# A change to a kernel

A Trainium2 kernel in raw Bass. Each change is traced through the code before it is run; then its result is given, and at the end why.

## The inputs

From the reference program:

~~~python
D_MODEL = 1024
BATCH = 1
SEQ = 1024
DEPTH = 2
DEC_BATCH = 8
DEC_SEQ = 8
PAST_LEN = 1024
PAGE_SIZE = 128
HEAD_DIM = 64
A_HEADS = 16
A_KV_HEADS = 4
A_GROUP = A_HEADS // A_KV_HEADS
A_WINDOW = 128
A_Q_W = A_HEADS * HEAD_DIM
A_KV_W = A_KV_HEADS * HEAD_DIM
A_QKV_WIDTH = A_Q_W + 2 * A_KV_W
B_SLOTS = 8
B_PATTERNS = ((128, 1), (512, 4), (2048, 16))
B_N_GROUPS = len(B_PATTERNS)
B_HEADS = B_N_GROUPS * B_SLOTS
B_MAX_WINDOW = max(w for w, _ in B_PATTERNS)
D_FF = -(-8 * D_MODEL // (3 * 256)) * 256
N_A_LAYERS = DEPTH // 2
N_B_LAYERS = DEPTH - N_A_LAYERS
BLOCK = 128
EPS = 1e-6
NEG = -1e30
kernel_name = 'yoco_swa_sink_dilated_decode_step'
_drawn_inputs = setup_inputs
def setup_inputs(seed: int = 0) -> dict:
    key = jax.random.key(seed)
    ks = jax.random.split(key, 18)
    wa = min(A_WINDOW, PAST_LEN)
    wb = min(B_MAX_WINDOW, PAST_LEN)
    def nrm(k, shape, scale=1.0):
        return scale * jax.random.normal(k, shape, jnp.float32)
    return {
        'x_prompt': nrm(ks[0], (BATCH, SEQ, D_MODEL)),
        'x_sample': nrm(ks[1], (DEC_BATCH, DEC_SEQ, D_MODEL)),
        'cache_a_k': nrm(ks[2], (N_A_LAYERS, DEC_BATCH, wa, A_KV_HEADS, HEAD_DIM)),
        'cache_a_v': nrm(ks[3], (N_A_LAYERS, DEC_BATCH, wa, A_KV_HEADS, HEAD_DIM)),
        'cache_b_k': nrm(ks[4], (DEC_BATCH, wb, B_SLOTS, HEAD_DIM)),
        'cache_b_v': nrm(ks[5], (DEC_BATCH, wb, B_SLOTS, HEAD_DIM)),
        'g_attn': 1.0 + nrm(ks[6], (DEPTH, D_MODEL), 0.05),
        'g_ffn': 1.0 + nrm(ks[7], (DEPTH, D_MODEL), 0.05),
        'w_qkv_a': nrm(ks[8], (N_A_LAYERS, D_MODEL, A_QKV_WIDTH), D_MODEL ** -0.5),
        'sinks_a': nrm(ks[9], (N_A_LAYERS, A_HEADS), 0.5),
        'w_o_a': nrm(ks[10], (N_A_LAYERS, A_Q_W, D_MODEL), A_Q_W ** -0.5),
        'g_kv': 1.0 + nrm(ks[11], (D_MODEL,), 0.05),
        'w_kv_s': nrm(ks[12], (D_MODEL, 2 * B_SLOTS * HEAD_DIM), D_MODEL ** -0.5),
        'w_q_b': nrm(ks[13], (N_B_LAYERS, D_MODEL, B_HEADS * HEAD_DIM), D_MODEL ** -0.5),
        'w_o_b': nrm(ks[14], (N_B_LAYERS, B_SLOTS * HEAD_DIM, D_MODEL), (B_SLOTS * HEAD_DIM) ** -0.5),
        'w_gate_up': nrm(ks[15], (DEPTH, D_MODEL, 2 * D_FF), D_MODEL ** -0.5),
        'w_down': nrm(ks[16], (DEPTH, D_FF, D_MODEL), D_FF ** -0.5),
        'g_final': 1.0 + nrm(ks[17], (D_MODEL,), 0.05),
    }
def setup_inputs(seed=0):
    import zlib
    import numpy as np
    out = dict(_drawn_inputs(seed))
    spreads = {}
    factors = {}
    for name, (base, spread) in spreads.items():
        noise = np.random.default_rng([zlib.crc32(name.encode()), seed]).standard_normal(out[name].shape)
        drawn = base * np.exp(spread * noise) if base else spread * noise
        out[name] = __import__('jax').numpy.asarray(drawn.astype(out[name].dtype))
    for name, factor in factors.items():
        out[name] = (out[name] * factor).astype(out[name].dtype)
    return out
~~~

## The kernel

This version passes the check below. Parts that the changes do not touch are left out, as marked.

~~~python
import numpy as np
import concourse.bass as bass
from concourse import mybir
from concourse.alu_op_type import AluOpType as ALU
F32 = mybir.dt.float32
F32R = mybir.dt.float32r
ACT = mybir.ActivationFunctionType
P = 128
DM = 1024
SEQ = 1024
NEWB, NEWT = 8, 8
NEW = NEWB * NEWT
TOK = SEQ + NEW
KT = DM // P
# ... lines 15 to 20 left out
FT = DFF // P
# ... lines 22 to 35 left out
NB = FT + QP * len(CK)
# ... lines 37 to 41 left out
def phases():
    return [("kA", 2, KT), ("vA", 2, KT), ("qA", 8, KT), ("oA", 8, KT),
            ("kB", 4, KT), ("vB", 4, KT), ("qB", 12, KT), ("oB", 8, 4)]
class Plan:
    def __init__(self):
        self.first, self.groups, self.count, self.depth, self.order = {}, {}, {}, {}, []
        self.scaled = {}
        s = g = z = 0
        for name, n, nk in phases():
            self.first[name], self.groups[name], self.count[name], self.depth[name] = s, g, n, nk
# ... lines 52 to 56 left out
    def end(self, name):
        return self.first[name] + self.count[name]
    def next(self, name):
        at = self.order.index(name) + 1
        return self.order[at] if at < len(self.order) else None
    def next_depth(self, name):
        return self.depth.get(self.next(name))
PLAN = Plan()
# ... lines 65 to 70 left out
def operand_blocks():
    x, r, s = (lambda *n: [("X", i) for i in n]), (lambda *n: [("R", i) for i in n]), (lambda *n: [("S", i) for i in n])
    first = [(e, k) for e in range(E7) for k in range(3)]
# ... lines 74 to 79 left out
    out = [(0, e, k, h) for (e, k), h in zip(first, home0)] + [(1, e, k, h) for (e, k), h in zip(second, home1)]
    return out + [(2, e, k, h) for (e, k), h in zip(third, home2)]
OPERANDS = operand_blocks()
OPERAND_AT = {(c, e, k): i for i, (c, e, k, h) in enumerate(OPERANDS)}
# ... lines 84 to 134 left out
def program(nc, t):
    from contextlib import ExitStack
    ctx = ExitStack()
    with ctx:
# ... lines 139 to 148 left out
        XH = at("XH", [P, KT * TOK + 64], o_xh, F32R)
        XL = at("XL", [P, KT * TOK + 64], o_xl, F32R)
        o_raw, o_wh, o_wl = take(8192), take(8192), take(8192)
        RAW = at("RAW", [P, 2, KT * P], o_raw)
        WH = at("WH", [P, 2, KT * P], o_wh, F32R)
        WL = at("WL", [P, 2, KT * P], o_wl, F32R)
# ... lines 155 to 164 left out
        R = base[0]
# ... lines 166 to 168 left out
        SLH = [at(f"SLH{q}", [P, HP * P], o_slots[q], F32R) for q in range(4)]
        SLL = [at(f"SLL{q}", [P, HP * P], o_slots[q] + 4 * HP * P, F32R) for q in range(4)]
        ROWS = [at(f"ROW{r}", [P, KT * P], o) for r, o in enumerate((o_raw, o_raw + 4096, R + 69632, R + 52224))]
# ... lines 172 to 221 left out
        QBR = at("QBR", [P, 12 * TOK], R, F32R)
        KB = at("KB", [P, 4 * SEQ], R + 52224)
        KNB = at("KNB", [P, 4, NEW], R + 68608)
        VNB = at("VNB", [P, 512], R + 69632)
        VST = at("VST", [P, MT, 512], R)
        WH2 = at("WH2", [P, 2, KT * P], R + 18432, F32R)
        WL2 = at("WL2", [P, 2, KT * P], R + 26624, F32R)
# ... lines 229 to 247 left out
        names = """raw0 raw1 wh wl slab free0 free1 vps vev_act vev_dve const gain pad
# ... lines 249 to 255 left out
            ka0 ka1 kwh kwl turn rows_out copies""".split()
        S = {n: ctx.enter_context(nc.semaphore("s_" + n)) for n in names}
# ... lines 258 to 266 left out
        def loop(eng, lo, hi, body):
            if hi - lo == 1:
                body(lo)
            elif hi > lo:
                with eng.Fori(lo, hi, 1) as i:
                    body(i)
        def groups_done(eng, name):
            for j in range(2):
                eng.wait_ge(S[f"free{j}"], PLAN.groups[name] + PLAN.count[name] // 2)
# ... lines 276 to 299 left out
        T_LAG, V_LAG = 2, 3
# ... lines 301 to 320 left out
                nc.vector.tensor_tensor(q[:, :, 384 * c // r:(384 * c + w) // r], src, rb, ALU.mult)
            nc.vector.tensor_tensor(QB[:, at * TOK + SEQ:(at + 1) * TOK], PS[:, 3 * j + 2, 256:320], RB[:, SEQ:TOK], ALU.mult).then_inc(S[f"free{j}"], 1)
        STEPS = 32
        TR_LAG, PV_LAG_A = 2, 3
        def width_a(U):
            return P if U % 8 == 0 else 256
        def set_a(p):
            return p % 2 if p >= STEPS - 6 else 0
        def free_a(p):
            return max(p - 1, 0) if p >= STEPS - 5 else p
        def bank_a(V):
            return 2 if V % 2 and V // 2 >= STEPS - 6 else 5
# ... lines 333 to 338 stand in the diff
            for m in range(0 if is_act else 1, MT, 2):
                if m == MT - 1:
                    eng.wait_ge(S["slab"], s + 2)
                else:
                    eng.wait_ge(S["vps"], (MT - 1) * which + m + 1)
                if is_act:
                    nc.scalar.activation(dst(m), PS[:, v_bank(which, m), 0:256], ACT.Copy, scale=RST[:, m:m + 1]).then_inc(S["vev_act"], 1)
                else:
                    nc.vector.tensor_scalar(dst(m), PS[:, v_bank(which, m), 0:256], RST[:, m:m + 1], None, ALU.mult).then_inc(S["vev_dve"], 1)
        def item_done(l, y):
            return S["part"], NI * l + y + 1
        def slot_free(l, y):
            if y < 4:
                return S["slab"], PLAN.end(("oA", "oB")[l]) - (y < 2)
# ... lines 353 to 385 left out
        def _(sp):
            def slab(s, j, nk, src):
                if not (isinstance(s, int) and s < 2):
                    sp.wait_ge(S["wh"], s - 1)
                    sp.wait_ge(S["wl"], s - 1)
                sp.dma_start(RAW[:, j, 0:nk * P], src).then_inc(S[f"raw{j}"], 16)
            def slabs(name, w, skip=0, upto=None):
                s0, n, nk = PLAN.first[name], PLAN.count[name], PLAN.depth[name]
                def pair(i):
                    for j in range(2):
                        src = w[2 * i + j] if isinstance(i, int) else w[ds(2 * i + j, 1)].rearrange("a p n -> (a p) n")
                        slab(s0 + 2 * i + j, j, nk, src)
                loop(sp, skip, n // 2 if upto is None else upto, pair)
# ... lines 399 to 427 left out
            def row_free(l, r):
                if r == 0:
                    sp.wait_ge(S["sa_outlo"] if l == 0 else S["sb_ol"], 4 if l == 0 else 16)
                    sp.wait_ge(S["slab"], PLAN.first[("oA", "oB")[l]] + 1)
                if r in (1, 2):
                    sp.wait_ge(S["wl"], PLAN.end(("oA", "oB")[l]) - (r == 1))
# ... lines 434 to 450 left out
            def spill(l, m):
                sp.wait_ge(S[f"free{m % 2}"], PLAN.groups[("oA", "oB")[l]] + m // 2 + 1)
# ... lines 453 to 481 left out
            def load(l, lo, hi):
                for i in range(lo, hi):
# ... lines 484 to 536 left out
            s0 = PLAN.first["kB"]
            sp.wait_ge(S["gwl"], E7 * (NB - 1))
            slab(s0, 0, KT, t["w_kB"][0])
            sp.wait_ge(S["gwl"], E7 * (NB - 1) + 6)
            slab(s0 + 1, 1, KT, t["w_kB"][1])
            slabs("kB", t["w_kB"], 1)
            slabs("vB", t["w_vB"])
            slabs("qB", t["w_qB"])
            sp.wait_ge(S["wl"], PLAN.end("qB"))
            sp.dma_start(TAB[0][:], t["tabB1"]).then_inc(S["tab1"], 16)
            sp.wait_ge(S["slab"], PLAN.end("qB"))
# ... lines 548 to 553 left out
            groups_done(sp, "qB")
# ... lines 555 to 608 left out
        def _(pool):
# ... lines 610 to 613 left out
            def scale(name, gain, lo=0, hi=None):
                s0, n = PLAN.first[name], PLAN.count[name]
                def pair(i):
# ... lines 617 to 622 left out
                loop(pool, lo, n // 2 if hi is None else hi, pair)
            def scale_keys(j, lo):
                w = RAW[:, j, lo * P:(lo + 4) * P].rearrange("p (k n) -> p k n", k=4)
                g = GAIN[:, lo:lo + 4].unsqueeze(2).to_broadcast([P, 4, P])
# ... lines 627 to 635 left out
            def scale_one(name, x, gain):
                s = PLAN.first[name] + x
# ... lines 638 to 641 left out
            groups_done(pool, "kA")
# ... lines 643 to 660 left out
            scale("kB", 2, 0, 1)
            scale("kB", 2, 1)
            scale("vB", 2)
            scale("qB", 3, 0, 1)
            groups_done(pool, "kB")
            pool.dma_start(t["bkT"], KB[:]).then_inc(S["rows_out"], 16)
            pool.dma_start(t["bkN"], KNB[:]).then_inc(S["rows_out"], 16)
# ... lines 668 to 671 left out
            scale("qB", 3, 1)
            groups_done(pool, "qB")
            pool.wait_ge(S["slab"], PLAN.end("qB"))
            nc.gpsimd.memset(SQN[0][:], 0.0).then_inc(S["sb_zero"], 1)
            pool.wait_ge(S["sb_zero"], 1)
            def reorder(x, p):
                r = PATTERNS[1 + x][1]
                nc.gpsimd.tensor_copy(KP[x][:, p * SEQ:(p + 1) * SEQ].rearrange("p (r i) -> p r i", r=r),
                                      KB[:, p * SEQ:(p + 1) * SEQ].rearrange("p (i r) -> p r i", r=r)).then_inc(S["kperm"], 1)
# ... lines 681 to 728 left out
                    add(n // 2, n % 2)
                    pool.wait_ge(S["c_add"], 2 * n + 2)
                if b + 2 < NEWB:
                    pattern_sums(b + 2)
                    pool.wait_ge(S["sb_add"], 5 * b + 15)
        @block.scalar
        def _(act):
            def split_hi(name, x, j, to=WH, after=2):
                s, nk = PLAN.first[name] + x, PLAN.depth[name]
                if after is not None and not (isinstance(s, int) and s < 2):
                    act.wait_ge(S["slab"], s + 1 - after)
                if name[0] == "o":
                    act.wait_ge(S[f"raw{j}"], 16 * raw_count(s, j))
# ... lines 742 to 753 stand in the diff
                            evac(i, j, s0 + 2 * i + j)
                loop(act, 0, n // 2 - 1, pair)
                pair(n // 2 - 1, True)
            def start(name):
                for j in range(2):
                    split_hi(name, j, j)
            def squares(norm, k, j):
                q = KT * norm + k
                if k >= 2 + (norm in (2, 4)):
                    act.wait_ge(S["sqs"], q - 1)
                nc.scalar.activation(square_home(norm, k, j), XT[:, ds(k * TOK, TOK)], ACT.Square).then_inc(S["sq"], 1)
            def high(k):
                nc.scalar.copy(XH[:, ds(k * TOK, TOK)], XT[:, ds(k * TOK, TOK)]).then_inc(S["xh"], 1)
            def roots(norm, columns=False):
                for c, (a, w) in enumerate(CH):
# ... lines 769 to 771 left out
                if columns:
                    act.wait_ge(S["sums"], PLAN_S[norm] + 4)
                    nc.scalar.activation(STD[:, 0:MT], PS[:, 7, 0:MT], ACT.Sqrt, bias=EPSB[:], scale=1.0 / DM).then_inc(S["std"], 1)
            def key_weights(j, lo):
                h = slice(lo * P, (lo + 4) * P)
                if lo == 0:
                    act.wait_ge(S["scaled"], j + 1)
                    nc.scalar.copy(WH[:, j, h], RAW[:, j, h]).then_inc(S["kwh"], 1)
                else:
                    act.wait_ge(S["scaled"], 2 + j + 1)
                    nc.scalar.copy(WH[:, j, h], RAW[:, j, h]).then_inc(S["wh"], 1)
# ... lines 783 to 795 left out
            for j in range(2):
                split_hi("vA", j, j, WHV, None)
            act.wait_ge(S["pad"], 1)
            roots(0, True)
            for j in range(2):
                split_hi("qA", j, j, WH, 4)
            act.wait_ge(S["rb"], 4)
            v_phase(act, PLAN.first["vA"], 0, lambda m: VA[:, m, :], True)
            def split_a(s):
                x = split_at(s, 0)
                if x is not None:
                    split_hi(*(("qA", x, x % 2) if x < 8 else ("oA", x - 8, x % 2)))
# ... lines 808 to 824 left out
            def out_hi(k):
                if k < KT - 1:
                    act.wait_ge(S["a_free"], k + 1)
                else:
                    act.wait_ge(S["slab"], PLAN.end("qA"))
                act.wait_ge(S["a_out"], 2 * k + 2)
                nc.scalar.copy(XH[:, k * TOK:k * TOK + SEQ], XT[:, k * TOK:k * TOK + SEQ]).then_inc(S["ohi"], 1)
            for s in range(STEPS + PV_LAG_A):
# ... lines 833 to 844 left out
                for k in OUT_AT.get(s, ()):
# ... lines 846 to 876 left out
            def prepare(l, y):
# ... lines 878 to 886 left out
                elif e == 1:
                    src = side(gate, 1, w)
                elif e == 2:
                    act.wait_ge(S["ws"], ws + 3)
                    src = side(gate, 0, w)
                elif e == 3:
                    act.wait_ge(S["ws"], ws + 2)
                    src = side(up, 0, w)
                elif e == 4:
                    act.wait_ge(S["ws"], ws + 1)
                    src = tiles_of(XS, w)
                elif e == 5:
# ... lines 899 to 908 left out
            def operands_at(l, n, place):
                for i in OPERANDS_IN.get((n, place), ()):
                    operand_hi(l, i)
            def operands_first(m):
# ... lines 913 to 920 left out
                if m == 6:
# ... lines 922 to 943 left out
                    act.wait_ge(S["slab"], PLAN.end("oA"))
# ... lines 945 to 964 left out
            def output_tiles(l, name, norm):
                for m in range(KT):
                    j = m % 2
                    if m + 2 < KT:
                        split_hi(name, m + 2, j)
                    if m == KT - 1:
                        prepare(l, 2)
                    act.wait_ge(S[f"free{j}"], PLAN.groups[name] + m // 2 + 1)
# ... lines 973 to 999 left out
            def factor_rows(l):
                for c, (a, w) in enumerate(CH):
                    act.wait_ge(S["trow"], 3 * l + c + 1)
                    nc.scalar.copy(RBF[:, a:a + w], PS[:, ROW_BANKS[c], 0:w]).then_inc(S["rb"], 1)
            def gate_up(l, f):
# ... lines 1005 to 1009 left out
                if (l, f) == (1, 0):
                    act.wait_ge(S["slab"], PLAN.end("oB"))
# ... lines 1012 to 1051 left out
            def down(l, n):
# ... lines 1053 to 1093 left out
                split_hi("kB", 0, 0)
                high_when(0, 5, 3)
                prepare(l, y + 6)
                tile_final(0, n, 9)
                high_when(0, 6, 3)
                squares(2, 6, 0)
                tile_final(0, n, 10)
                high_when(0, 7, 3)
                act.wait_ge(*item_done(0, NI - 1))
                split_hi("kB", 1, 1)
                squares(2, 7, 1)
            def ffn(l):
                for f in range(FT):
                    gate_up(l, f)
                for n in range(FT, NB):
                    down(l, n)
# ... lines 1110 to 1122 stand in the diff
            def exp_b(c, e):
                U, w = CALLS[c][e]
                g, p, blk = unit_b(U)
                act.wait_ge(S["ttr"], U + 1)
                for kk in range(2):
                    s = SB[:, c % 3, (2 * e + kk) * w:(2 * e + kk + 1) * w]
                    ins = nc.scalar.activation(s, s, ACT.Exp, bias=ST[:, g, blk, 2 * p + kk:2 * p + kk + 1], scale=-1.0,
                                               accum_out=ST[:, g, blk, 8 + 2 * p + kk:9 + 2 * p + kk])
                ins.then_inc(S["exp"], 1)
            def probs_b(c):
                act.wait_ge(S["tr"], 2 * c + 2)
                if c:
                    act.wait_ge(S["pv"], c)
                nc.scalar.copy(PT[:, 1, :], PS[:, 3, :]).then_inc(S["pev1"], 1)
            for s in range(C3 + T_LAG):
# ... lines 1138 to 1140 left out
                if s >= T_LAG:
                    probs_b(s - T_LAG)
# ... lines 1143 to 1176 left out
                c = CW[:, g, 4 * h:4 * h + 4, 2 * p:2 * p + 2].unsqueeze(3).to_broadcast([P, 4, 2, HD])
                nc.scalar.copy(CB[:, n % 2, :].rearrange("p (b k d) -> p b k d", b=4, k=2), c).then_inc(S["c_b"], 1)
            def merge_hi(p):
                act.wait_ge(S["c_add"], 4 * p + 4)
                nc.scalar.copy(outputs(QBR, 1)[:, p, 0:SEQ], outputs(QB, 0)[:, p, 0:SEQ]).then_inc(S["c_hi"], 1)
            sample(0)
            act.wait_ge(S["c_d"], 2)
            nc.scalar.activation(CW[:], CW[:], ACT.Exp).then_inc(S["c_x"], 1)
            sample(1)
            def spread(lo, hi):
                for n in range(lo, hi):
                    merge_spread(n // 6, n // 3 % 2, n % 3)
            spread(0, 2)
# ... lines 1190 to 1202 stand in the diff
                if b == NEWB - 2:
                    act.wait_ge(S["sb_pv"], NEWB - 2)
                    act.wait_ge(S["rows_out"], 80)
                    start("oB")
            output_tiles(1, "oB", 3)
            ffn(1)
            def last_square(m, h, step):
                tile_final(1, NB - 1, step)
                if m == 6 and h == 0:
                    act.wait_ge(S["sqs"], 5 * KT - 3)
                if m == 7 and h == 1:
                    act.wait_ge(S["sqs"], 5 * KT - 2)
                nc.scalar.activation(half(SQ[:, m % 2, :], h), x_half(m, h), ACT.Square).then_inc(S["tsq"], 1)
# ... lines 1216 to 1223 left out
            last_square(7, 1, 8)
            last_square(6, 1, 9)
            act.wait_ge(S["tsq"], 3)
            by_gain(6)
            by_gain(7, HALF, HALF)
            last_square(7, 0, 10)
            last_root(1)
            act.wait_ge(S["tsq"], 4)
            by_gain(7, 0, HALF)
            last_root(0)
        @block.vector
        def _(dve):
            def split_lo(s, j, nk, hi=WH, lo=WL):
# ... lines 1237 to 1249 stand in the diff
                            evac(i, j, s)
                if peel:
                    pair(0)
                loop(dve, int(peel), n // 2 - 1, pair)
                pair(n // 2 - 1, True)
            def start(name):
                for j in range(2):
                    split_lo(PLAN.first[name] + j, j, PLAN.depth[name])
            def low(x, k, j=None):
                dve.wait_ge(S["xh"], KT * NORMED[x] + k + 1)
                nc.vector.tensor_tensor(XL[:, ds(k * TOK, TOK)], XT[:, ds(k * TOK, TOK)],
                                        XH[:, ds(k * TOK, TOK)].bitcast(F32), ALU.subtract).then_inc(S["xn"], 1)
            def add_squares(norm, k, j):
# ... lines 1263 to 1265 left out
                elif k == 0:
# ... lines 1267 to 1270 left out
            def rstd(norm, columns=False):
                for c, (a, w) in enumerate(CH):
                    dve.wait_ge(S["std"], PLAN_S[norm] + c + 1)
                    nc.vector.reciprocal(RB[:, a:a + w], RB[:, a:a + w]).then_inc(S["rb"], 1)
                if columns:
                    dve.wait_ge(S["std"], PLAN_S[norm] + 4)
                    nc.vector.reciprocal(RST[:, 0:MT], STD[:, 0:MT]).then_inc(S["rb"], 1)
                dve.wait_ge(S["rb"], PLAN_R[norm] + 3 + columns)
            nc.vector.memset(XH[:, KT * TOK:].bitcast(F32), 0.0)
            nc.vector.memset(XL[:, KT * TOK:].bitcast(F32), 0.0)
            def key_weights(j, lo):
                h = slice(lo * P, (lo + 4) * P)
                dve.wait_ge(S["kwh" if lo == 0 else "wh"], j + 1)
                nc.vector.tensor_tensor(WL[:, j, h], RAW[:, j, h], WH[:, j, h].bitcast(F32),
                                        ALU.subtract).then_inc(S["kwl" if lo == 0 else "wl"], 1)
# ... lines 1286 to 1296 left out
            for j in range(2):
                split_lo(PLAN.first["vA"] + j, j, KT, WHV, WLV)
# ... lines 1299 to 1303 left out
            def evac_kA(i, j, s):
                dve.wait_ge(S["slab"], s + 1)
# ... lines 1306 to 1309 left out
            for j in range(2):
                split_lo(PLAN.first["qA"] + j, j, KT)
            v_phase(dve, PLAN.first["vA"], 0, lambda m: VA[:, m, :], False)
            def evac_rows(dst, new):
                def evac(i, j, s):
                    dve.wait_ge(S["slab"], s + 1)
                    n = 2 * i + j
                    times_rms(dst[:, ds(n * SEQ, 768)], j, 0, 768)
                    times_rms(dst[:, ds(n * SEQ + 768, 256)], j, 768, 256)
                    times_rms(new[:, ds(n, 1), :].rearrange("p a n -> p (a n)"), j, SEQ, NEW).then_inc(S[f"free{j}"], 1)
                return evac
            def queries_a(s):
                j = s % 2
                dve.wait_ge(S["slab"], PLAN.first["qA"] + s + 1)
# ... lines 1324 to 1326 left out
            def scores_a(U):
# ... lines 1328 to 1332 left out
                dve.sem_inc(S["turn"], 1)
# ... lines 1334 to 1362 left out
            for s in range(STEPS + PV_LAG_A):
                if s % 4 == 0 and s < STEPS:
                    queries_a(s // 4)
                if 0 <= s - TR_LAG < STEPS:
                    probs_a(s - TR_LAG)
                if 0 < s <= STEPS:
                    sums_a(2 * s - 1)
                if s < STEPS:
                    scores_a(2 * s)
                    scores_a(2 * s + 1)
                if s < STEPS:
                    sums_a(2 * s)
                x = split_at(s, 1)
                if x is not None:
# ... lines 1377 to 1383 stand in the diff
            dve.wait_ge(S["nsink"], 2)
            for b in range(NEWB):
                dve.wait_ge(S["sa_s"], b + 1)
                nc.vector.tensor_tensor_reduce(out=PSA[:, b, 0:P], in0=PS[:, 6 + b % 2, 0:P], in1=TSA[:, 0:P], scale=-SCALE,
                                               scalar=SINKS[:, 1:2], op0=ALU.add, op1=ALU.min,
                                               accum_out=SM[:, 8 + b:9 + b]).then_inc(S["sa_ttr"], 1)
                dve.wait_ge(S["sa_ttr"], 2 * b + 1)
                w0 = P + 56 - 8 * b
                nc.vector.tensor_tensor_reduce(out=PSA[:, b, P:192], in0=PS[:, 6 + b % 2, P:192], in1=TSA[:, w0:w0 + 64],
                                               scale=-SCALE, scalar=SM[:, 8 + b:9 + b], op0=ALU.add, op1=ALU.min,
                                               accum_out=SM[:, b:b + 1]).then_inc(S["sa_ttr"], 1)
                if b == 1:
# ... lines 1396 to 1435 left out
            def prepare(l, y):
# ... lines 1437 to 1441 left out
                hi, lo = tiles_of(SLH[slot_of(y)], w).bitcast(F32), tiles_of(SLL[slot_of(y)], w)
# ... lines 1443 to 1445 left out
                nc.vector.tensor_tensor(lo, src, hi, ALU.subtract).then_inc(S["gwl"], 1)
# ... lines 1447 to 1461 left out
            def operands_at(l, n, place):
                for i in OPERANDS_IN.get((n, place), ()):
# ... lines 1464 to 1518 left out
            def output_tiles(l, name, norm):
                s0, nk = PLAN.first[name], PLAN.depth[name]
                for m in range(KT):
                    j = m % 2
                    if m + 2 < KT:
                        split_lo(s0 + m + 2, j, nk)
                    dve.wait_ge(S["slab"], s0 + m + 1)
# ... lines 1526 to 1655 left out
            def down(l, n):
                y, q, D, last = E7 * n, n - FT, 10 * dense_block(l, n), n == NB - 1
# ... lines 1658 to 1664 left out
                def after(e):
# ... lines 1666 to 1683 left out
                after(1)
                step(2, pieced(x11), pieced(x11), acc(2))
                if last and l == 0:
                    low(2, 0)
                if not last:
# ... lines 1689 to 1692 left out
                after(2)
                step(3, pieced(UB[0][:]), pieced(UB[0][:]), acc(1))
                step(4, x12, x12, UB[0][:])
                if last and l == 0:
                    low(2, 1)
                    low(2, 2)
                if not last:
                    prepare(l, y + 6)
                    operands_at(l, n, 3)
                after(3)
                step(5, pieced(UB[1][:]), pieced(UB[0][:]), acc(3))
                step(6, both, both, UB[1][:].unsqueeze(1).to_broadcast([P, 2, HALF]))
                if last:
# ... lines 1706 to 1712 left out
                after(4)
                step(7, pieced(x12), pieced(x12), acc(0))
                step(8, pieced(x22), pieced(x22), acc(0))
                if last:
                    prepare(l, y + 6)
                    if l == 0:
                        split_lo(PLAN.first["kB"], 0, KT)
# ... lines 1720 to 1726 left out
                after(5)
                step(9, pieced(x12), pieced(x12), acc(2))
                if not last:
# ... lines 1730 to 1744 left out
            def ffn(l):
                for f in range(FT):
                    gate_up(l, f)
                for n in range(FT, NB):
                    down(l, n)
                if l == 1:
                    add_half(6, 1, 3)
                last_part(l, NB - 1)
                if l == 0:
                    low(2, 6)
                    low(2, 7)
                    split_lo(PLAN.first["kB"] + 1, 1, KT)
                    add_squares(2, 6, 0)
                    add_squares(2, 7, 1)
# ... lines 1759 to 1770 stand in the diff
            dve.wait_ge(S["vnew"], 1)
            dve.wait_ge(S["vst_out"], 32)
            s0 = PLAN.first["qB"]
            for n in range(PLAN.count["qB"]):
                if n < PLAN.count["qB"] - 2:
                    split_lo(s0 + n + 2, n % 2, KT)
                dve.wait_ge(S["slab"], s0 + n + 1)
                store_q(n, n % 2, PATTERNS[n // 4][1])
            def scores_b(c):
                dve.wait_ge(S["score"], c + 1)
                if c >= 3:
                    dve.wait_ge(S["tr"], 2 * c - 4)
                for e, (U, w) in enumerate(CALLS[c]):
# ... lines 1784 to 1787 left out
                    dve.sem_inc(S["turn"], 1)
# ... lines 1789 to 1807 left out
            dve.wait_ge(S["slab"], PLAN.end("qB"))
            for s in range(C3 + V_LAG):
# ... lines 1810 to 1813 left out
                if 0 <= s - T_LAG < C3:
                    probs_b(s - T_LAG)
# ... lines 1816 to 1856 left out
            def sample(b):
# ... lines 1858 to 1862 left out
                dve.sem_inc(S["turn"], 1)
                n = 0
                for bank, c0, w, tab, off in segs:
# ... lines 1866 to 1870 left out
                    dve.sem_inc(S["turn"], 1)
# ... lines 1872 to 1881 left out
            def sample_out(b):
                for kk in range(2):
                    dve.wait_ge(S["sb_oh"], 2 * b + kk + 1)
                    src = PS[64 * kk:64 * kk + 64, 7, P:2 * P].rearrange("p (a n) -> p a n", a=4)[:, :, 8 * kk:8 * kk + 8]
                    hi, lo = (outputs(QBR, z)[64 * kk:64 * kk + 64, :, SEQ + b * NEWT:SEQ + (b + 1) * NEWT] for z in (1, 2))
                    nc.vector.tensor_tensor(lo, src, hi.bitcast(F32), ALU.subtract).then_inc(S["sb_ol"], 1)
# ... lines 1888 to 1910 left out
            ffn(1)
            def last_reciprocal(h):
                dve.wait_ge(S["tstd"], 2 + 2 - h)
                rst, std = (x[:, 6 * h:6 * h + 6].rearrange("p (c m) -> p c m", c=2) for x in (RST, STD))
                nc.vector.reciprocal(rst[:, :, 0:2], std[:, :, 0:2])
                nc.vector.reciprocal(rst[0:16, :, 2:3], std[0:16, :, 2:3]).then_inc(S["trst"], 1)
            def last_product(h, k):
                dve.wait_ge(S["trow"], 6 + 2 - h)
                dve.wait_ge(S["yg"], k + 2 if k < KT - 2 else 8 if h else 9)
                y = XT[:, k * TOK:(k + 2) * TOK].rearrange("p (t h c n) -> p t h c n", t=2, h=2, c=2)[:, :, h]
                b = 2 * (1 - h)
                nc.vector.tensor_tensor(y, y, PS[:, b:b + 2, 0:CHK].unsqueeze(1).to_broadcast([P, 2, 2, CHK]), ALU.mult).then_inc(S["yt"], 1)
# ... lines 1923 to 1951 stand in the diff
                        if name == "kB" and isinstance(i, int) and i == 0:
                            pe.wait_ge(S["rev"], 10 * len(CK) * QP - 1 + j)
                        slab(s0 + 2 * i + j, j, nk, hi, lo, g0 + i, operand, free and j == 1)
                        if norm is not None and isinstance(i, int) and i + j == 0:
# ... lines 1956 to 1962 stand in the diff
                    slab(s0 + n - 2, 0, nk, hi, lo, g0 + n // 2 - 1, operand)
            def sums(norm, columns=False):
                pe.wait_ge(S["sqs"], KT * (norm + 1))
                for c, (a, w) in enumerate(CH):
                    if c == 2:
                        pe.wait_ge(S["std"], PLAN_S[norm] + 1)
                    mm(PS[:, 6 + c % 2, 0:w], ONES[:], SQS[:, a:a + w], start=True, stop=True).then_inc(S["sums"], 1)
                if columns:
                    pe.wait_ge(S["std"], PLAN_S[norm] + 2)
                    for m in range(MT):
                        ins = mm(PS[:, 7, m:m + 1], SQS[:, m * P:(m + 1) * P], ONES[:, 0:1], start=True, stop=True)
                    ins.then_inc(S["sums"], 1)
            def v_phase(s, which, norm, hi=WH, lo=WL, after=None):
                pe.wait_ge(S["wl"], s + 2)
                for m in range(MT):
                    n = m + MT * (which == 2)
                    if n < 2:
                        pe.wait_ge(S["std"], PLAN_S[norm] + 3 + n)
                    if n == 2:
                        groups_done(pe, after)
                    if n >= 8:
                        w, x = (which, n - 8) if which < 2 else (2, n - 17) if n >= 17 else (1, n - 8)
                        pe.wait_ge(S["vev_dve" if x % 2 else "vev_act"], (4 if x % 2 else 5) * w + x // 2 + 1)
                    for k in range(KT):
                        for n, (w, x) in enumerate(((hi, XH), (hi, XL), (lo, XH))):
                            ins = mm(PS[:, v_bank(which, m), 0:256].rearrange("p (a n) -> p a n", a=2),
                                     x[:, k * TOK + m * P:k * TOK + (m + 1) * P], w[:, :, k * P:(k + 1) * P],
                                     start=(k == 0 and n == 0), stop=(k == KT - 1 and n == 2))
                    if m == MT - 1:
                        ins.then_inc(S["slab"], 2)
                    else:
                        ins.then_inc(S["vps"], 1)
# ... lines 1995 to 1999 left out
            XHT, XLT = tiles(XH), tiles(XL)
            pe.wait_ge(S["pad"], 3)
            def key_chunks(j, k, n, w, x):
                for c, (a, width) in enumerate(CH):
# ... lines 2004 to 2013 left out
            for k in range(KT):
                pe.wait_ge(S["xh"], k + 1)
                for j in range(2):
                    if k == 0:
                        pe.wait_ge(S["kwh"], j + 1)
                    if k == 4:
                        pe.wait_ge(S["wh"], j + 1)
                    key_chunks(j, k, 0, WH, XH)
                for j in range(2):
                    if k == 0:
                        pe.wait_ge(S["kwl"], j + 1)
                    if k == 4:
                        pe.wait_ge(S["wl"], j + 1)
                    key_chunks(j, k, 1, WL, XH)
# ... lines 2028 to 2031 left out
                for j in range(2):
                    ins = key_chunks(j, k, 2, WH, XL)
                    if k == KT - 1:
                        ins.then_inc(S["slab"], 1)
# ... lines 2036 to 2042 left out
            v_phase(PLAN.first["vA"], 0, 0, WHV, WLV, after="kA")
            def dense_a(s, k):
                j, first = s % 2, PLAN.first["qA"]
                if k == 0:
                    pe.wait_ge(S["wl"], first + s + 1)
                for n, (w, x) in enumerate(((WH, XH), (WH, XL), (WL, XH))):
                    for c, (a, width) in enumerate(CH):
                        if k == 0 and n == 0 and s:
                            if c < 2:
                                pe.wait_ge(S["qev"], 3 * (s - 1) + c + 1)
                            else:
                                pe.wait_ge(S[f"free{1 - j}"], PLAN.groups["qA"] + (s - 1) // 2 + 1)
                        ins = mm(PS[:, c, 0:width], w[:, j, k * P:(k + 1) * P], x[:, k * TOK + a:k * TOK + a + width],
                                 start=(k == 0 and n == 0), stop=(k == KT - 1 and n == 2))
                if k == KT - 1:
                    ins.then_inc(S["slab"], 1)
                elif s == KT - 1:
# ... lines 2060 to 2072 left out
            def transposes_a(V):
# ... lines 2074 to 2078 left out
                elif V // 2 == STEPS - 6:
                    pe.wait_ge(S["a_pev1"], p)
                    pe.wait_ge(S["free1"], PLAN.groups["oA"])
# ... lines 2082 to 2157 left out
            def dense_o(j, k, chunks):
                for n, (w, x) in enumerate(((WH, XH), (WH, XL), (WL, XH))):
# ... lines 2160 to 2164 left out
            groups_done(pe, "qA")
# ... lines 2166 to 2171 left out
            for j in range(2):
                pe.wait_ge(S["wl"], PLAN.first["oA"] + j + 1)
# ... lines 2174 to 2186 left out
            for j in range(2):
                for k in range(KT):
                    ins = dense_o(j, k, (2,))
                ins.then_inc(S["slab"], 1)
            def rest_o(i, free=False):
                for j in range(2):
                    slab(PLAN.first["oA"] + 2 * i + j, j, KT, XHT, XLT, PLAN.groups["oA"] + i, None, free and j == 1)
            loop(pe, 1, 3, rest_o)
            rest_o(3, True)
            def operand(l, n, e, k):
# ... lines 2197 to 2206 left out
            def product(l, n, e, a):
                q, w = slot_of(E7 * n + e), wide(n)
                pe.wait_ge(S["gwl"], NI * l + E7 * n + e + 1)
                for k in range(w):
                    hi, lo = operand(l, n, e, k)
                    for i, (s, x) in enumerate(((SLH[q], hi), (SLH[q], lo), (SLL[q], hi))):
# ... lines 2213 to 2232 left out
            def bank_turn(l, n, a):
                if n == 0:
                    for j in ((0,), (), (0, 1), (1,))[a]:
                        pe.wait_ge(S[f"free{j}"], PLAN.groups[("oA", "oB")[l]] + KT // 2)
                elif n <= FT:
# ... lines 2238 to 2257 left out
                    pe.wait_ge(S["gev"], 7 * (FT * l + n) + 1)
                else:
                    pe.wait_ge(S["rev"], 10 * dense_block(l, n) + 2)
                product(l, n, 5, 2)
                if n == 0:
                    factor_rows(l)
                if gate:
                    pe.wait_ge(S["gev"], 7 * (FT * l + n) + 3)
                else:
                    pe.wait_ge(S["rev"], 10 * dense_block(l, n) + 5)
                product(l, n, 6, 3)
            def ffn(l):
                for n in range(NB):
# ... lines 2271 to 2281 stand in the diff
                for e, (U, w) in enumerate(CALLS[c]):
                    g, p, blk = unit_b(U)
                    if g and U % 32 == 0:
                        pe.wait_ge(S["kperm"], 4 * g)
                    keys = KB if g == 0 else KP[g - 1]
                    key = blk if g == 2 else blk - blk % 2 if g == 1 else max(blk - 1, 0)
                    q, k = q_at(g, p) * TOK + blk * P, p * SEQ + key * P
                    for kk in range(2):
                        r = slice(64 * kk, 64 * kk + 64)
                        ins = mm(PS[:, bank_b(c, kk), e * w:(e + 1) * w], QB[r, q:q + P], keys[r, k:k + w], start=True, stop=True)
                ins.then_inc(S["score"], 1)
            def transposes_b(c):
# ... lines 2294 to 2302 left out
            def values_b(c):
                for h in range(2):
                    pe.wait_ge(S[f"pev{h}"], c + 1)
                for e, (U, w) in enumerate(CALLS[c]):
                    g, p, blk = unit_b(U)
                    if U % 32 == 0:
                        pe.wait_ge(S[f"vg{g % 2}"], (16, 64, 48)[g])
                    if p == 0 and U >= 8:
                        pe.wait_ge(S["oev"], U // 4 - 1)
                    m0 = blk if g == 2 else blk - blk % 2 if g == 1 else max(blk - 1, 0)
                    for x in range(w // P):
                        for kk in range(2):
                            d, o = (2 * p + kk) * HD, (2 * e + kk) * w + x * P
                            ins = mm(PS[64 * kk:64 * kk + 64, 4 + blk % 2, p * P:(p + 1) * P], VG[g % 2][:, m0 + x, d:d + HD],
                                     PT[:, o // 512, o % 512:o % 512 + P], start=(x == 0), stop=(x == w // P - 1))
                ins.then_inc(S["pv"], 1)
            for s in range(C3 + V_LAG):
                if s < C3:
# ... lines 2321 to 2326 stand in the diff
                sq, kc = SQN[b % 2], KC[b]
                pe.wait_ge(S["sb_stage"], 2 * b + 2)
                pe.wait_ge(S[f"kc{b % 2}"], 16 * (b // 2 + 1))
                if b:
                    pe.wait_ge(S["sb_ttr"], 4 * b)
                quad = [slice(32 * p, 32 * p + 32) for p in range(4)]
                for p in range(4):
                    mm(PS[quad[p], 3, 0:512], sq[:, 2, p, :], kc[:, p, 0:512], start=True, stop=True)
                for p in range(4):
                    mm(PS[quad[p], 4, 0:512], sq[:, 1, p, :], kc[:, p, 256:768], start=True, stop=True)
                for p in range(4):
                    k1 = kc[:, p, 256:768].rearrange("p (c n) -> p c n", c=2)[:, :, 192:256]
                    mm(PS[quad[p], 1, 0:P].rearrange("p (c n) -> p c n", c=2), sq[:, 0, p, :], k1, start=True, stop=True)
                for g in range(NG):
                    c0 = P + g * NEW
                    for p in range(4):
                        ins = mm(PS[quad[p], 1, c0:c0 + NEW], sq[:, g, p, :], KNB[:, p, :], start=True, stop=True)
# ... lines 2344 to 2405 left out
            t_phase("oB", part(1), part(2), lambda k: pe.wait_ge(S["c_lo"], k + 1))
# ... lines 2407 to 2479 left out
def kernel(**inputs):
# ... lines 2481 to 2502 left out
    for l in range(2):
        gu, dn = x["w_gate_up"][l], x["w_down"][l]
        f0 = 0
        for c, n in enumerate(FCH):
# ... lines 2507 to 2542 left out
~~~

## The check

Each version is built for the chip and then run in the instruction-level simulator with its race detector on. The run must end, and the outputs must be finite and agree with the reference within bounds. A version can fail by a data race, a semaphore race, a deadlock, NaN or inf, wrong values, a read of memory that it has not written, or a refusal by the build. The simulator fills memory that was never written with NaN and refuses most reads of bytes that still belong to an earlier tile. The race detector takes semaphore waits and drains, with what follows from them, as order. Queue order serves between TensorE's matmuls and transposes, except in the row-tile case below; on another engine it does not order a compute instruction's write after an earlier compute instruction's read, whatever the distance. It also counts as data races, when nothing orders them, two engines on one PSUM bank and 32-partition quadrant, reads included; two matmuls from different row tiles of one tiling mode into one bank and quadrant; and two Pool instructions in which different Q7 cores both read or both write the same 16 partitions, the cores being counted from each operand's start partition. A wait on an engine's compute instruction covers its earlier compute instructions. Most reads of SBUF or PSUM bytes last written under another tensor's name are refused, padding included.

## Change 1, to the kernel above

~~~diff
--- before.py
+++ after.py
@@ -333,6 +333,7 @@
         def split_at(s, at):
             return 2 + s // 4 if s % 4 == at and s < STEPS else None
         OUT_AT = {25: (0, 1), 26: (2, 3), 27: (4,), 28: (5,), 31: (6,), 34: (7,)}
+        LOW_AT = {26: (0, 1), 28: (2, 3), 29: (4,), 30: (5,), 32: (6,)}
         def v_bank(which, m):
             return (6, 7, 0, 1, 2, 3, 4, 5)[(m + MT * (which == 2)) % 8]
         def v_phase(eng, s, which, dst, is_act):
@@ -742,12 +743,14 @@
                 else:
                     act.wait_ge(S["scaled"], 2 + PLAN.scaled[name] + x + 1)
                 nc.scalar.copy(to[:, j, 0:nk * P], RAW[:, j, 0:nk * P]).then_inc(S["wh"], 1)
-            def t_phase(name, evac, prefetch=True):
+            def t_phase(name, evac, prefetch=True, turn=None):
                 s0, n = PLAN.first[name], PLAN.count[name]
                 def pair(i, last=False):
                     for j in range(2):
                         if not last:
                             split_hi(name, 2 * i + j + 2, j)
+                        elif turn is not None:
+                            split_hi(PLAN.next(name), j, j, turn, 4)
                         elif prefetch and PLAN.next(name) and not (j and name == "oA"):
                             split_hi(PLAN.next(name), j, j)
                         if evac:
@@ -1110,13 +1113,13 @@
             output_tiles(0, "oA", 1)
             ffn(0)
             roots(2, True)
-            t_phase("kB", None)
+            t_phase("kB", None, turn=WH2)
             act.wait_ge(S["rb"], PLAN_R[2] + 4)
             for j in range(2):
-                split_hi("vB", 2 + j, j, WH2, 4)
+                split_hi("vB", 2 + j, j, WH, 3 + j)
             v_phase(act, PLAN.first["vB"], 1, lambda m: VST[:, m, 0:256], True)
             for j in range(2):
-                split_hi("qB", j, j, WH, 3 + j)
+                split_hi("qB", j, j, WH2, 3)
             v_phase(act, PLAN.first["vB"] + 2, 2, lambda m: VST[:, m, 256:512], True)
             t_phase("qB", None, prefetch=False)
             act.wait_ge(S["slab"], PLAN.end("qB"))
@@ -1190,13 +1193,16 @@
             for b in range(NEWB):
                 sample_keys(b)
                 n = pieces(b)
+                early = len(n) == 1 and 3 * n[0] + 4 < 24
                 if n:
-                    spread(3 * n[0] + 2, 3 * n[0] + 3)
+                    spread(3 * n[0] + 2, 3 * n[0] + 3 + early)
                 sample_norm(b)
+                if early:
+                    spread(3 * n[0] + 4, 3 * n[0] + 5)
                 if b + 2 < NEWB:
                     sample(b + 2)
                 sample_out(b)
-                if n:
+                if n and not early:
                     spread(3 * n[0] + 3, min(3 * n[-1] + 5, 24))
                 if b % 2 == 1:
                     merge_hi(b // 2)
@@ -1237,13 +1243,15 @@
                 dve.wait_ge(S["wh"], s + 1)
                 nc.vector.tensor_tensor(lo[:, j, 0:nk * P], RAW[:, j, 0:nk * P], hi[:, j, 0:nk * P].bitcast(F32),
                                         ALU.subtract).then_inc(S["wl"], 1)
-            def t_phase(name, evac, prefetch=True, peel=False):
+            def t_phase(name, evac, prefetch=True, peel=False, turn=None):
                 s0, n, nk = PLAN.first[name], PLAN.count[name], PLAN.depth[name]
                 def pair(i, last=False):
                     for j in range(2):
                         s = s0 + 2 * i + j
                         if not last:
                             split_lo(s + 2, j, nk)
+                        elif turn is not None:
+                            split_lo(s + 2, j, nk, *turn)
                         elif prefetch and PLAN.next_depth(name) and not (j and name == "oA"):
                             split_lo(s + 2, j, PLAN.next_depth(name))
                         if evac:
@@ -1377,7 +1385,7 @@
                     split_lo(PLAN.first["qA"] + x, x % 2, KT)
                 if s == STEPS - 4:
                     queries_new()
-                for k in OUT_AT.get(s - 1, ()):
+                for k in LOW_AT.get(s, ()):
                     out_lo(k)
             dve.wait_ge(S["tsa"], 32)
             nc.vector.tensor_scalar(SINKS[:, 1:2], SINKS[:, 0:1], -1.0, None, ALU.mult).then_inc(S["nsink"], 1)
@@ -1759,12 +1767,12 @@
             output_tiles(0, "oA", 1)
             ffn(0)
             rstd(2, True)
-            t_phase("kB", evac_rows(KB, KNB))
+            t_phase("kB", evac_rows(KB, KNB), turn=(WH2, WL2))
             for j in range(2):
-                split_lo(PLAN.first["vB"] + 2 + j, j, KT, WH2, WL2)
+                split_lo(PLAN.first["vB"] + 2 + j, j, KT)
             v_phase(dve, PLAN.first["vB"], 1, lambda m: VST[:, m, 0:256], False)
             for j in range(2):
-                split_lo(PLAN.first["qB"] + j, j, KT)
+                split_lo(PLAN.first["qB"] + j, j, KT, WH2, WL2)
             v_phase(dve, PLAN.first["vB"] + 2, 2, lambda m: VST[:, m, 256:512], False)
             dve.wait_ge(S["vev_act"], 15)
             nc.vector.tensor_copy(VNB[:], VST[:, 8, :]).then_inc(S["vnew"], 1)
@@ -1923,29 +1931,30 @@
             last_reciprocal(1)
             add_half(7, 0, 4)
             last_product(1, 0)
+            last_product(1, 2)
             last_reciprocal(0)
-            for h, k in ((1, 2), (1, 4), (1, 6), (0, 0), (0, 2), (0, 4), (0, 6)):
+            for h, k in ((1, 4), (1, 6), (0, 0), (0, 2), (0, 4), (0, 6)):
                 last_product(h, k)
         @block.tensor
         def _(pe):
             mm = nc.tensor.matmul
             def tiles(x, first=0):
                 return lambda k, a, n: x[:, (k + first) * TOK + a:(k + first) * TOK + a + n]
-            def slab(s, j, nk, hi, lo, fill, operand, release=False):
+            def slab(s, j, nk, hi, lo, fill, operand, release=False, wh=WH, wl=WL):
                 pe.wait_ge(S["wl"], s + 1)
                 if not (isinstance(fill, int) and fill == 0):
                     pe.wait_ge(S[f"free{j}"], fill)
                 for k in range(nk):
                     if operand:
                         operand(k)
-                    for n, (w, x) in enumerate(((WH, hi), (WH, lo), (WL, hi))):
+                    for n, (w, x) in enumerate(((wh, hi), (wh, lo), (wl, hi))):
                         for c, (a, width) in enumerate(CH):
                             ins = mm(PS[:, 3 * j + c, 0:width], w[:, j, k * P:(k + 1) * P], x(k, a, width),
                                      start=(k == 0 and n == 0), stop=(k == nk - 1 and n == 2))
                     if release and k < nk - 1:
                         ins.then_inc(S["xfree"], 1)
                 ins.then_inc(S["slab"], 1)
-            def t_phase(name, hi, lo, operand, norm=None, columns=False, last=False, release=False):
+            def t_phase(name, hi, lo, operand, norm=None, columns=False, last=False, release=False, skip=0):
                 s0, n, nk, g0 = PLAN.first[name], PLAN.count[name], PLAN.depth[name], PLAN.groups[name]
                 def pair(i, free=False):
                     for j in range(2):
@@ -1956,7 +1965,7 @@
                             sums(norm, columns)
                 if norm is not None:
                     pair(0)
-                loop(pe, 0 if norm is None else 1, n // 2 - last - release, pair)
+                loop(pe, skip if norm is None else 1, n // 2 - last - release, pair)
                 if release:
                     pair(n // 2 - 1, True)
                 if last:
@@ -2271,11 +2280,14 @@
                     seven(l, n)
             ffn(0)
             t_phase("kB", XHT, XLT, xn_ready(2), 2, True)
-            v_phase(PLAN.first["vB"], 1, 2, after="kB")
-            v_phase(PLAN.first["vB"] + 2, 2, 2, WH2, WL2)
+            v_phase(PLAN.first["vB"], 1, 2, WH2, WL2, after="kB")
+            v_phase(PLAN.first["vB"] + 2, 2, 2)
             v_read(3)
-            t_phase("qB", XHT, XLT, None)
-            groups_done(pe, "qB")
+            for j in range(2):
+                slab(PLAN.first["qB"] + j, j, KT, XHT, XLT, PLAN.groups["qB"], None, wh=WH2, wl=WL2)
+            t_phase("qB", XHT, XLT, None, skip=1)
+            pe.wait_ge(S["free0"], PLAN.groups["qB"] + PLAN.count["qB"] // 2)
+            pe.wait_ge(S["free1"], PLAN.groups["qB"] + PLAN.count["qB"] // 2 - 1)
             def scores_b(c):
                 if c >= 2:
                     pe.wait_ge(S["ttr"], CALLS[c - 2][-1][0] + 1)
@@ -2321,6 +2333,8 @@
                     scores_b(s)
                 if s >= V_LAG:
                     values_b(s - V_LAG)
+                if s == T_LAG:
+                    pe.wait_ge(S["free1"], PLAN.groups["qB"] + PLAN.count["qB"] // 2)
                 if 0 <= s - T_LAG < C3:
                     transposes_b(s - T_LAG)
             def sample_scores(b):
~~~

### Trace

1. The hunks, in the diff's order.
 - `LOW_AT` is a new table of steps for `out_lo(k)`.
 - ACT `t_phase` takes `turn`; its last pair splits the next phase into `turn` with `after` 4.
 - ACT for kB/vB/qB: vB 0,1 go to WH2, vB 2,3 to WH with `3 + j`, qB 0,1 to WH2 with a plain `3`.
 - ACT sample loop: some `spread` calls move earlier (CB, semaphore `c_b`).
 - DVE `t_phase` takes `turn` as a pair of buffers; DVE `out_lo` follows `LOW_AT`.
 - DVE for kB/vB/qB: the same buffer exchange, WH2/WL2.
 - DVE tail: `last_product(1, 2)` moves ahead of `last_reciprocal(0)`.
 - PE `slab` gains `wh`, `wl`; `t_phase` gains `skip`; the vB phases exchange buffers; qB slabs 0,1 read WH2/WL2; the `free1` wait for qB is split in two.

2. `LOW_AT`. The old DVE steps were 26:(0,1), 27:(2,3), 28:(4), 29:(5), 32:(6). The new ones are 26:(0,1), 28:(2,3), 29:(4), 30:(5), 32:(6). Index 7 was requested at s = 35 before, and s ends at 34, so it was never issued in this loop either way. The set of tiles is unchanged and the order is the same. Three entries come one step later. The body of `out_lo` and the PE consumers around it are left out, so nothing further is settled here.

3. Memory of the new buffers. VST is 9 * 512 * 4 = 18432 bytes at R, ending at R+18432. WH2 is 8192 bytes at R+18432 and ends at R+26624. WL2 ends at R+34816. KB starts at R+52224. So VST, WH2, WL2 and KB are disjoint. QBR covers R to R+52224 and overlaps WH2 and WL2. Whether `store_q(0)` writes bytes of WH2[:, 1] while slab 1 of qB reads them depends on QB's address and on `q_at`, both left out.

4. The slab numbers. Let V = first of vB and Q = first of qB; vB has 4 slabs, so Q = V + 4. The kB phase raises `slab` to V. Each `v_phase` on PE raises `slab` only at its last tile: `ins.then_inc(S["slab"], 2)` when m == MT - 1. So the values are V, then V+2, then V+4 = Q. The value V+3 never stands alone.

5. The kB turn on ACT. `split_hi("vB", j, j, WH2, 4)` waits for V + j + 1 - 4, which is V-3 for j = 0 and V-2 for j = 1. In the last kB pair, PE reaches these at the end of kB slabs 0 and 1, and PE's progress there needs `wh`/`wl` of kB slabs already issued. DVE splits them with `split_lo(s + 2, j, nk, *turn)`, s + 2 = V + j, into the same WH2/WL2. Both sides and PE's `v_phase(PLAN.first["vB"], 1, 2, WH2, WL2, after="kB")` agree on the buffer.

6. vB 2,3 into WH. `split_hi("vB", 2 + j, j, WH, 3 + j)` waits for V + 2 + j + 1 - 3 - j = V for both j. That is the end of kB, the last reader of WH. The `3 + j` exists to keep both halves at the same value. PE needs no vB 2,3 data before V, so no cycle arises; closed.

7. qB 0,1 into WH2. The line is `split_hi("qB", j, j, WH2, 3)`, and the wait is `act.wait_ge(S["slab"], s + 1 - after)`. For j = 0: Q + 1 - 3 = Q-2 = V+2, the end of the first V phase, the last reader of WH2. For j = 1: Q + 1 + 1 - 3 = Q-1 = V+3. By step 4 that value is passed only when the second V phase has finished and `slab` is V+4. The removed line used `3 + j`, giving Q-2 for j = 1 as well. Question: can PE finish the second V phase while ACT stands at this wait?

8. PE's second phase is `v_phase(PLAN.first["vB"] + 2, 2, 2)`, so which = 2 and n = m + 9.
 - m = 0: n = 9, (w, x) = (1, 1), waits `vev_dve` >= 4 + 0 + 1 = 5.
 - m = 1: n = 10, (1, 2), waits `vev_act` >= 5 + 1 + 1 = 7.
 - m = 7: n = 16, (1, 8), waits `vev_act` >= 5 + 4 + 1 = 10.
 - m = 8: n = 17, (2, 0), waits `vev_act` >= 10 + 0 + 1 = 11.
 The bank agrees: `v_bank(2, 8)` has index 17 % 8 = 1, bank 7, and `v_bank(2, 0)` has index 9 % 8 = 1, also bank 7. Tile 8 must follow the evacuation of tile 0.

9. ACT's supply of `vev_act`. Each ACT `v_phase` evacuates m = 0, 2, 4, 6, 8, five increments. vA gives 5 and the first vB phase gives 10. The eleventh comes from m = 0 of `v_phase(act, PLAN.first["vB"] + 2, 2, ...)`. In ACT's program that call stands after the loop with `split_hi("qB", 1, 1, WH2, 3)`. ACT therefore waits for `slab` >= V+3, which only PE's tile 8 brings, and tile 8 waits for `vev_act` >= 11, which only ACT brings after that wait. The other `slab` producers are later PE instructions. DVE cannot help: it increments `vev_dve`, and its own qB slab 1 split waits on `wh`, which ACT has not issued. The cycle is closed on every schedule.

10. Remaining places. qB on PE: two slabs from WH2, then `skip=1` starts at pair 1, so slabs are neither repeated nor lost. The `free1` wait is one group lower and completed at s == T_LAG before `transposes_b`; `scores_b` bank use rests on `bank_b`, left out. The tail's `last_product(1, 2)` needs `trow` >= 7 as (1, 0) did and `yg` >= 4. `spread` keeps its piece order: 3n+2, 3n+3, 3n+4. None of these is reached before the vB stop.

11. Weighing. The layout question of step 3 is only possible and lies after the second V phase. The cycle of steps 7 to 9 is certain and comes first: ACT waits for `slab` V+3 and PE waits for `vev_act` 11. The forecast is a deadlock in the second V phase.

Verdict before the run: it deadlocks (chance of passing: 3 in 100).

### Result

The version deadlocked.

~~~text
DeadlockException: Deadlock detected!
simulate(): machine quiescent with 46 timeline(s) still parked — deadlock:
  core 0 I-1063: parked on SemWait { wait: SyncWait { sync_type: semaphore, id: 102, ant_name: Some("s_wh"), wait_mode: sem_ge_reg, wait_value: None, wait_reg: Some("SP_tmp_1060") }, receive_overhead_ns: 0 }
  core 0 I-2013: parked on SemWait { wait: SyncWait { sync_type: semaphore, id: 108, ant_name: Some("s_vev_act"), wait_mode: sem_ge_imm, wait_value: Some(15), wait_reg: None }, receive_overhead_ns: 8 }
  core 0 I-21337: parked on SemWait { wait: SyncWait { sync_type: semaphore, id: 108, ant_name: Some("s_vev_act"), wait_mode: sem_ge_imm, wait_value: Some(11), wait_reg: None }, receive_overhead_ns: 29 }
~~~

## Trying a fix

Steps 7 to 9 found it. `s_vev_act` at 11 is the wait of PE's tile 8; ACT stands before its eleventh evacuation, at the `slab` wait V+3 of `split_hi("qB", j, j, WH2, 3)`. `3 + j` asks V+2, when WH2's last reader is done.

~~~diff
--- before.py
+++ after.py
@@ -1120,5 +1120,5 @@
             v_phase(act, PLAN.first["vB"], 1, lambda m: VST[:, m, 0:256], True)
             for j in range(2):
-                split_hi("qB", j, j, WH2, 3)
+                split_hi("qB", j, j, WH2, 3 + j)
             v_phase(act, PLAN.first["vB"] + 2, 2, lambda m: VST[:, m, 256:512], True)
             t_phase("qB", None, prefetch=False)
~~~

Both qB splits now wait for V+2, which the first V phase brings, so ACT reaches its eleventh `vev_act` while PE still reads only WH and WL. No count changes and WH2 has no reader left. Risks that the stop hid are `store_q` against WH2 and WL2, the banks of `scores_b` before the later `free1` wait, and the earlier `spread` calls; all rest partly on left-out lines. A pass is likely. Chance of passing: 85 in 100.

The patched version passed the check.

The pass confirms that ACT gets past the qB split for j = 1 and that the whole step then ends with right values; the patched version was not run on a chip. The patch cures the fault and keeps both buffer exchanges. The three printed lines of the deadlock show PE's wait for `s_vev_act` at 11 but not ACT's own wait, which follows from the code and from the one line that cured it. Each hunk was run only with the others, so none is proven alone. The forecast's doubts about `store_q` and `scores_b` rest on left-out lines.

## Why change 1 failed

The rule is arithmetic from the code: where a phase raises `slab` by two at once and needs evacuations that ACT makes only after the prefetch, neither half of that prefetch may ask for more than the value in front of that jump. The line that the change removed kept to this with `3 + j`; the change used the same form for vB 2,3 and dropped it for qB. By the same arithmetic a plain `4` would also keep to it: it asks for V+1 and V+2, and both are reached when `slab` becomes V+2. A chip would hang too (not run): the Trainium skill's page on debugging hangs names unsatisfiable semaphore waits as a cause.

The trace in hindsight. The forecast was right, by the real cause. Step 7 decided it, step 4 supplied the jump of two, and steps 8 and 9 closed the cycle; these steps hold. Step 3's doubt about QBR over WH2, step 2's left-out `out_lo` body and step 10's unseen `bank_b` rested on left-out lines. The patched version keeps all three places as the change made them, and the simulator found no fault there; for a chip they stay open.

To carry over. When a prefetch waits on a semaphore that a phase raises by more than one at once, compute each half's wait value and the increment that really reaches it, and check that this increment does not itself need work that the waiter does only after the wait.
